# A change to a kernel

A Trainium2 kernel in Tile. Each change is traced through the code before it is run; then its result is given, and at the end why.

## The inputs

From the reference program:

~~~python
D_MODEL = 1024
BATCH = 1
SEQ = 256
DEPTH = 2
HEAD_DIM = 64
NSA_Q_HEADS = 6
NSA_KV_HEADS = 2
NSA_HPG = NSA_Q_HEADS // NSA_KV_HEADS
NSA_WIDTH = NSA_Q_HEADS * HEAD_DIM
N_BRANCH = 3
NSA_KV_COLS = N_BRANCH * 2 * NSA_KV_HEADS * HEAD_DIM
CMP_BLOCK = 32
CMP_STRIDE = 16
CMP_HIDDEN = 64
SEL_BLOCK = 64
SEL_TOP_N = 16
WINDOW = 512
FORCE_SCORE = 1.0e4
GLA_HEADS = 6
GLA_DK = 32
GLA_DV = 64
GLA_WIDTH = GLA_HEADS * GLA_DV
GLA_GATE_RANK = 16
GLA_GATE_NORM = 16.0
GLA_CHUNK = 64
POOL_WINDOWS = (2, 4, 8, 16)
POOL_GROUPS = 4
POOL_GROUP = 64
POOL_WIDTH = POOL_GROUPS * POOL_GROUP
MIX_WIDTH = NSA_WIDTH + GLA_WIDTH + POOL_WIDTH
SPLIT_SIZES = (NSA_WIDTH, NSA_KV_COLS, NSA_Q_HEADS * N_BRANCH,
               GLA_HEADS * GLA_DK, GLA_HEADS * GLA_DK, GLA_WIDTH, GLA_GATE_RANK, GLA_WIDTH,
               POOL_WIDTH)
P_IN = sum(SPLIT_SIZES)
D_FF = 4 * D_MODEL
ROPE_THETA = 500000.0
ROPE_DIM = HEAD_DIM // 4
Q_BLOCK = 128
SEL_Q_BLOCK = 32
LN_EPS = 1e-5
CONV_A = 4
def setup_inputs(seed=0):
    out = dict(first_inputs(seed))
    for name, value in second_inputs(seed + 1).items():
        if name != "x":
            out[name + "_2"] = value
    return out
def setup_inputs(seed=0):
    import zlib
    import numpy as np
    out = dict(_drawn_inputs(seed))
    spreads = {}
    factors = {'gla_b_gate': 8.0,
     'gla_norm_g': 8.0,
     'pool_scale': 8.0,
     'l0_lru_b_a_2': 39.829,
     'l0_lru_b_x_2': 8.0,
     'l0_ffn_conv_b_2': 5.399,
     'l1_ssm_conv_b_2': 7.753,
     'l1_ffn_conv_b_2': 8.0,
     'cmp_pos': 4.088}
    for name, (base, spread) in spreads.items():
        noise = np.random.default_rng([zlib.crc32(name.encode()), seed]).standard_normal(out[name].shape)
        drawn = base * np.exp(spread * noise) if base else spread * noise
        out[name] = __import__('jax').numpy.asarray(drawn.astype(out[name].dtype))
    for name, factor in factors.items():
        out[name] = (out[name] * factor).astype(out[name].dtype)
    return out
~~~

## The kernel

This version passes the check below. Parts that the changes do not touch are left out, as marked.

~~~python
from contextlib import ExitStack
import numpy as np
import concourse.bass as bass
import concourse.tile as tile
from concourse import mybir
F32 = mybir.dt.float32
F32R = mybir.dt.float32r
U32 = mybir.dt.uint32
AF = mybir.ActivationFunctionType
OP = mybir.AluOpType
AX = mybir.AxisListType
PSUM = bass.MemoryType.PSUM
# ... lines 13 to 30 left out
def _cols(v):
    return np.ascontiguousarray(np.asarray(v).reshape(-1, 128).T)
OFF = np.cumsum([0, 384, 768, 18, 192, 192, 384, 16, 384, 256])
def _w_in_groups():
    q0, kv0, gt0, gq0, gk0, gv0, gl0, og0, pu0 = OFF[:9]
    kv = lambda b, j, g: list(kv0 + ((b * 2 + j) * 2 + g) * 64 + np.arange(64))
    g_k = [c for b in range(3) for g in range(2) for c in kv(b, 0, g)]
    g_q = [q0 + (g * 3 + h) * 64 + d for h in range(3) for g in range(2) for d in range(64)]
    g_q += [gt0 + (g * 3 + h) * 3 + b for b in range(3) for h in range(3) for g in range(2)]
    g_q += list(gl0 + np.arange(16))
    g_v = [c for b in (1, 2) for g in range(2) for c in kv(b, 1, g)]
    g_gv = list(gv0 + np.arange(384))
    fm = [c for g in range(2) for c in kv(0, 1, g)]
# ... lines 44 to 49 left out
def prep1(i, add, vec):
    x = np.asarray(i["x"])[0]
    add("xT", _row_chunks(x.T, 8)[0])
    for l in range(L):
# ... lines 54 to 74 left out
        bd = np.zeros((2, 128, 128), np.float32)
        for g in range(4):
            s = (g % 2) * 64
            bd[g // 2, s:s + 64, s:s + 64] = pw[g]
        g2 = np.zeros((128, 192), np.float32)
        g2[:16] = np.asarray(i["gla_w_gate2"])[l]
        add(f"sm{l}", np.concatenate([c2, np.concatenate([pos, pos]), bd[0], bd[1], g2], 1))
        b = np.zeros((128, 3), np.float32)
        b[:64] = np.asarray(i["gla_b_gate"])[l].reshape(3, 64).T
# ... lines 84 to 88 left out
def consts1(add):
# ... lines 90 to 92 left out
    bd = np.zeros((128, 128), np.float32)
    bd[:64, :64] = bd[64:, 64:] = 1.0 / 64
    add("ones64", bd)
# ... lines 96 to 143 left out
        yield from all_(f"fupa{l}")
        yield from all_(f"fupb{l}")
        for m in range(8):
            yield f"fdna{l}", m, 1024
            if m % 2 == 0:
                yield f"fdnb{l}", m // 2, 768
class Kern:
    def __init__(self, ctx, tc, a, vecs, nvec):
        self.ctx, self.tc, self.nc, self.a, self.vecs = ctx, tc, tc.nc, a, vecs
        E = ctx.enter_context
        self.const = E(tc.tile_pool(name="const", bufs=1))
        self.wraw = E(tc.tile_pool(name="wraw", bufs=3))
        self.whl = E(tc.tile_pool(name="whl", bufs=6))
        self.pp = E(tc.tile_pool(name="pp", bufs=1, space=PSUM))
        self.gi = 0
        self.nvec = nvec
        self.epst = {}
        self.order, self.raws = weights(a), []
    def tables(self, name, behind=None):
        with self.tc.issue_after(behind.ins) if behind else ExitStack():
            self.nc.scalar.preload_act_table_set(name)
    def eps(self, v):
        if v not in self.epst:
            t = self.const.tile([128, 1], F32, name=f"c{len(self.epst)}")
            self.nc.vector.memset(t, v)
            self.epst[v] = t
        return self.epst[v]
    def cload(self, name, pool=None, eng=None):
        ap = self.a[name]
        t = (pool or self.const).tile(list(ap.shape), F32, name=name)
        (eng or self.nc.sync).dma_start(t, ap)
        return t
    def v(self, name, k=0, p=128):
        o = self.vecs[name] + k
        return self.vec[0:p, o:o + 1]
    BANKS = {"mm": 2, "a": 2, "b": 1, "c": 1, "d": 2}
    GEMM = ("mm", "mm", "a", "a", "b", "c")
    def bank(self, tag="d"):
        return self.pp.tile([128, 512], F32, tag=tag, bufs=self.BANKS[tag], name=tag)
    def mbank(self):
        return self.bank("mm")
    def gbank(self):
        self.gi += 1
        return self.bank(self.GEMM[self.gi % len(self.GEMM)])
    def wchunk(self, ap, piece=1024):
        key, out = self.ready
        assert key == (ap.tensor.name, ap.offset, piece), (key, ap.tensor.name, ap.offset, piece)
        self.advance()
        return out
    def fetch(self):
        nxt = next(self.order, None)
        if nxt:
            name, i, piece = nxt
            ap = self.a[name][i]
            n = ap.shape[-1]
            raw = self.wraw.tile([128, 2048], F32, tag="raw", name="raw")
            self.dma = self.nc.sync.dma_start(raw[:, :n], ap)
            self.raws.append(((ap.tensor.name, ap.offset, piece), raw, n, piece))
    def advance(self):
        nc = self.nc
        if not self.raws:
            return
        key, raw, n, piece = self.raws.pop(0)
        out = []
        for s in range(0, n, piece):
            h = self.whl.tile([128, 1024], F32R, tag="wh", name="wh")[:, :piece]
            l = self.whl.tile([128, 1024], F32R, tag="wl", name="wl")[:, :piece]
            nc.scalar.activation(h, raw[:, s:s + piece], AF.Copy)
            nc.vector.tensor_tensor(l, raw[:, s:s + piece], h, op=OP.subtract)
            out.append((h, l))
        self.ready = key, out
        self.fetch()
    def warm(self, n, x, behind=None):
        with self.tc.issue_after(behind.ins) if behind else ExitStack():
            d = self.bank()
            for _ in range(n):
                self.nc.tensor.matmul(d[:, 0:128], lhsT=x, rhs=x, start=True, stop=True)
    def mm3(self, out, lh, ll, rh, rl, first, last, **kw):
        mm = self.nc.tensor.matmul
# ... lines 223 to 228 stand in the diff
    def layernorm(self, pool, h, g, b, xh, xl, after=None, nd=7):
        nc = self.nc
        V, A = nc.vector, nc.scalar
        nt = lambda name: pool.tile([128, 272], F32, name=name, tag=name, bufs=1)[:, :256]
        z0 = nt("z0")
        csb = pool.tile([128, 272], F32R, name="c", tag="u", bufs=2)[:, :256]
        acc = pool.tile([128, 512], F32, name="acc2", tag="acc2", bufs=1)
        state = {}
        if xh is not None:
            gb = view(self.vec, self.vecs[g], [[1, 8], [8, 2]])
            assert self.vecs[b] == self.vecs[g] + 8
            self.split(*(x[:, :, 256:258] for x in self.X), gb)
        def first(k, y):
            if k == 0:
                V.scalar_tensor_tensor(z0, h[:, 0], ALPHA, y, op0=OP.mult, op1=OP.add)
                cp = self.bank()
                nc.tensor.matmul(cp[:, :256], lhsT=self.ones, rhs=z0, start=True, stop=True)
                A.activation(csb, cp[:, :256], AF.Copy, scale=1.0 / 128)
                V.tensor_tensor(h[:, 0], z0, csb, op=OP.subtract)
            else:
                V.scalar_tensor_tensor(h[:, k], h[:, k], ALPHA, y, op0=OP.mult, op1=OP.add)
        def shift(o):
            nc.tensor.matmul(o, lhsT=self.minus, rhs=csb, start=False, stop=True)
        def add(k, y):
            V.tensor_tensor(h[:, k], y, h[:, k], op=OP.add)
        def head():
            st = state["st"]
            m, m2, rs = nt("m"), nt("z0"), nt("rs")
            self.mrs = m, rs
            A.activation(m2, st[:, 0:256], AF.Square, scale=1.0 / D)
            V.scalar_tensor_tensor(m2, st[:, 256:512], 1.0 / D, m2, op0=OP.mult, op1=OP.subtract)
            A.activation(m, st[:, 0:256], AF.Copy, scale=1.0 / D)
            A.activation(m2, m2, AF.Ln, bias=self.eps(LN_EPS))
            A.activation(rs, m2, AF.Exp, scale=-0.5)
            for k in range(3):
                V.tensor_tensor(h[:, k], h[:, k], m, op=OP.subtract)
        def stats(k):
            if xh is not None:
                A.activation(xh[:, k], h[:, k], AF.Copy, scale=self.v(g, k))
                V.scalar_tensor_tensor(xl[:, k], h[:, k], self.v(g, k), xh[:, k], op0=OP.mult, op1=OP.subtract)
            sq = pool.tile([128, 272], F32, name="sq", tag="sq", bufs=3)[:, :256]
            A.activation(sq, h[:, k], AF.Square)
            if k == 0:
                state["sq"] = sq
            elif k == 1:
                V.tensor_tensor(acc[:, 0:256], h[:, 0], h[:, 1], op=OP.add)
                V.tensor_tensor(acc[:, 256:512], state["sq"], sq, op=OP.add)
            elif k < nd:
                V.tensor_tensor(acc[:, 0:256], acc[:, 0:256], h[:, k], op=OP.add)
                V.tensor_tensor(acc[:, 256:512], acc[:, 256:512], sq, op=OP.add)
            else:
                mm = nc.tensor.matmul
                if k == nd:
                    state["st"] = self.bank()
                    mm(state["st"], lhsT=self.ones, rhs=acc, start=True, stop=False, skip_group_check=True)
                st = state["st"]
                mm(st[:, 0:256], lhsT=self.ones, rhs=h[:, k], start=False, stop=k == 7, skip_group_check=True)
                last = mm(st[:, 256:512], lhsT=self.ones, rhs=sq, start=False, stop=k == 7, skip_group_check=True)
                if k == 7:
                    if xh is None:
                        self.warm(WARM, self.ones, last)
                    head()
        def finish():
            m, rs = self.mrs
            for k in range(8):
                V.scalar_tensor_tensor(h[:, k], h[:, k], self.v(g, k), rs, op0=OP.mult, op1=OP.mult)
                if xh is not None:
                    A.activation(xh[:, k], h[:, k], AF.Identity, bias=self.v(b, k))
                    V.scalar_tensor_tensor(xl[:, k], h[:, k], self.v(b, k), xh[:, k], op0=OP.add, op1=OP.subtract)
                else:
                    A.activation(h[:, k], h[:, k], AF.Identity, bias=self.v(b, k))
                    after(k)
                if k + 3 < 8:
                    V.tensor_tensor(h[:, k + 3], h[:, k + 3], m, op=OP.subtract)
            if xh is not None:
                for k in range(8):
                    A.activation(h[:, k], h[:, k], AF.Identity, bias=self.v(b, k))
        return first, shift, add, stats, finish
# ... lines 307 to 319 left out
        V, A = self.nc.vector, self.nc.scalar
# ... lines 321 to 327 left out
    def first_block(self, h, after, late):
        with ExitStack() as c:
# ... lines 330 to 351 left out
            self.S = self.c1.tile([64, 3, 3, 128], F32, name="S")
# ... lines 353 to 362 left out
            for l in range(L):
                with ExitStack() as c2:
                    self.p1 = c2.enter_context(tc.tile_pool(name="p1", bufs=1))
                    self.w1 = c2.enter_context(tc.tile_pool(name="w1", bufs=2))
                    finish = self.mix1(l, h, xh, xl, finish)
                with ExitStack() as c2:
                    self.p1 = c2.enter_context(tc.tile_pool(name="p1f", bufs=1))
                    self.w1 = c2.enter_context(tc.tile_pool(name="w1f", bufs=2))
                    finish = self.ffn1(l, h, xh, xl, after, finish)
            finish()
    def mix1(self, l, h, xh, xl, finish):
        nc, a, p1, w1, k1 = self.nc, self.a, self.p1, self.w1, self.k1
        mm = nc.tensor.matmul
        tr = lambda out, in_: nc.tensor.transpose(out, in_, self.ident[:in_.shape[0], :in_.shape[0]])
        V, A = nc.vector, nc.scalar
# ... lines 378 to 384 left out
        rst = p1.tile([64, 768], F32, name="rst", tag="kT")
        icnt = p1.tile([128, 512], F32, name="icnt", tag="vsb")
# ... lines 387 to 390 left out
        def stage(i):
            if l == 0:
                with self.tc.issue_after(self.dma.ins):
# ... lines 394 to 421 left out
        def behind(f, *args):
            with self.tc.issue_after(self.pe.ins):
# ... lines 424 to 444 left out
        def to_T(dst, src):
            for j in range(3):
                b = self.bank()
                for t in range(2):
                    tr(b[:, t * 128:t * 128 + 128], src[:, t, 2 * j:2 * j + 2].rearrange("p a b -> p (a b)"))
# ... lines 450 to 454 left out
        qT = p1.tile([128, 3, 256], F32, name="qT", tag="qT")
# ... lines 456 to 458 left out
        gq = p1.tile([64, 3, 256], F32, name="gq", tag="gq")
        gk = p1.tile([64, 3, 256], F32, name="gk", tag="gk")
        def ev_g(p, ps):
            s, b = self.normed(ps) if l else (ps, None)
            for i, t in enumerate((gq, gk)):
# ... lines 464 to 482 left out
        def gates():
            b = self.bank()
            for t in range(2):
                tr(b[0:16, t * 128:t * 128 + 128], gsb[:, t, 18:34])
# ... lines 487 to 494 left out
        def pool(p):
            u = up[:, p]
            s2, s4, s8 = (w1.tile([128, 512], F32, name="P", tag="P", bufs=3) for _ in range(3))
# ... lines 498 to 517 left out
        def front():
            G.extend(self.gla_front(l, gq, gk, glT, wg2, rst))
            for p in range(2):
                pool(p)
        kT = p1.tile([128, 3, 256], F32, name="kT", tag="kT")
# ... lines 523 to 528 left out
        def blocks():
            to_T(kT, ksb)
            for j, src in enumerate((kT[:, 0], vcT)):
# ... lines 532 to 554 left out
        def compressed():
            cb = self.bank()
            for g in range(2):
                mm(cb[g * 64:g * 64 + 64, 0:15], lhsT=w2[0:64], rhs=hx[0:64, g * 15:g * 15 + 15], start=True, stop=True)
            vb = self.bank()
            for g in range(2):
                mm(vb[0:96, g * 64:g * 64 + 64], lhsT=self.hxz[64:128, g], rhs=w2[64:128], start=True, stop=True)
                A.activation(self.kcb[g * 64:g * 64 + 64, g * 16:g * 16 + 15], cb[g * 64:g * 64 + 64, 0:15], AF.Copy)
            A.activation(vc, vb[0:96, 0:128], AF.Copy)
        vsb = p1.tile([128, 2, 256], F32, name="vsb", tag="vsb")
        gv = p1.tile([128, 2, 384], F32, name="gv", tag="tb")
        gos = p1.tile([128, 3, 256], F32, name="gos", tag="gos")
        tok(3, lambda t, ps: A.activation(gv[:, t], ps[:, :384], AF.Copy), {0: front, 5: lambda: to_T(qT, qsb)})
        tok(0, lambda t, ps: A.activation(ksb[:, t].rearrange("p a b -> p (a b)"), ps[:, :384], AF.Copy),
            {2: pooled, 6: lambda: self.gla_ends(gq, G)})
# ... lines 570 to 587 left out
        nsa = self.nsa(l, qT, kT, vsb, vc, sg, mh, ml)
# ... lines 589 to 592 left out
        tok(2, lambda t, ps: A.activation(vsb[:, t], ps[:, :256], AF.Copy), {0: last_gla, 2: step, 4: step, 6: step})
# ... lines 594 to 602 left out
    def gemm(self, chunks, nk, per, xh, xl, sink, shift=None, N=256, bank=None, between=None):
# ... lines 604 to 612 left out
                        if between and k in (1, 4):
                            between()
                    if m and shift:
                        shift(o)
                    sink(m, o)
                    m += 1
    def ffn1(self, l, h, xh, xl, after, finish):
        nc, a, p1, w1 = self.nc, self.a, self.p1, self.w1
        V, A = nc.vector, nc.scalar
        hh = p1.tile([128, 32, 256], F32R, name="hh", tag="hh")
        hl = p1.tile([128, 32, 256], F32R, name="hl", tag="hl")
        px = self.gemm_x(a[f"wupa{l}"])
        finish()
        def relu2(m, o, **kw):
            r = w1.tile([128, 256], F32, name="r", tag="r")
            v = w1.tile([128, 256], F32, name="v", tag="v")
            A.activation(r, o, AF.Relu, **kw)
            V.tensor_tensor(v, r, r, op=OP.mult)
            self.split(hh[:, m], hl[:, m], v)
        for m in range(4):
            t, b = self.normed(px[m])
            relu2(m, t, scale=-1.0, bias=b)
        self.gemm(a[f"wupb{l}"], 8, 2, xh, xl, lambda m, o: relu2(4 + m, o), bank=self.gbank)
        nxt = (xh, xl) if l < L - 1 else (None, None, after)
        first, shift, add, stats, finish = self.layernorm(self.nrm, h, f"ln2_g{l}", f"ln2_b{l}", *nxt)
        for m in range(8):
            o = self.gbank()[:, :256]
            for half in range(2):
                pcs = self.wchunk(a[f"wdn{l}"][m * 2 + half])
                for j in range(16):
                    k = half * 16 + j
                    wh, wl = pcs[j // 8]
                    s = slice((j % 8) * 128, (j % 8) * 128 + 128)
                    self.mm3(o, wh[:, s], wl[:, s], hh[:, k], hl[:, k], k == 0, k == 31 and not m)
            if m:
                shift(o)
            first(m, o)
            stats(m)
        return finish
    def sigm_from_neg(self, out, nx):
        A = self.nc.scalar
        A.activation(out, nx, AF.Exp)
        A.activation(out, out, AF.Ln, bias=1.0)
        A.activation(out, out, AF.Exp, scale=-1.0)
    def nsa(self, l, qT, kT, vsb, vc, sg, mh, ml):
        nc, p1, w1 = self.nc, self.p1, self.w1
        mm, V, A = nc.tensor.matmul, nc.vector, nc.scalar
        tr = lambda out, in_: nc.tensor.transpose(out, in_, self.ident)
        nm = self.k1["nmask"]
        gp = [slice(g * 64, g * 64 + 64) for g in range(2)]
        qs = [slice(t * 128, t * 128 + 128) for t in range(2)]
        state, o = {}, {}
        def compressed(t):
            P = w1.tile([128, 6, 16], F32, name="pc", tag="pc")
            sc = self.bank("b")
            for h in range(3):
                mm(sc[:, h * 32:h * 32 + 32], lhsT=qT[:, h, qs[t]], rhs=self.kcb, start=True, stop=True)
            V.scalar_tensor_tensor(P, sc[:, 0:96].rearrange("p (s n) -> p s n", n=16), 0.125,
                                   view(nm, 384 + 16 * t, [[0, 6], [1, 16]]), op0=OP.mult, op1=OP.add)
            m = w1.tile([128, 6], F32, name="cm", tag="cm")
            V.tensor_reduce(m, P, axis=AX.X, op=OP.max)
            V.tensor_scalar(m, m, -1.0e25, None, op0=OP.max)
            V.tensor_tensor(P, P, view(m, 0, [[1, 6], [0, 16]]), op=OP.subtract)
            A.activation(P, P, AF.Exp)
            V.tensor_reduce(m, P, axis=AX.X, op=OP.add)
            V.tensor_scalar(m, m, 1e-30, None, op0=OP.max)
            V.reciprocal(m, m)
            V.tensor_tensor(m, m, sg[:, t, 0:6], op=OP.mult)
            V.tensor_tensor(P, P, view(m, 0, [[1, 6], [0, 16]]), op=OP.mult)
            state["c", t] = P
        def compressed_T(t):
            ct = self.bank("b")
            tr(ct[0:96, 0:128], state["c", t].rearrange("p s n -> p (s n)"))
            for h in range(3):
                r = slice(h * 32, h * 32 + 32)
                A.activation(self.cTb[r, h], ct[r, 0:128], AF.Copy)
        def begin(t):
            o[t] = self.bank("c")
            mm(o[t][:, 0:384], lhsT=vc, rhs=self.cTb.rearrange("p h q -> p (h q)"), start=True, stop=False,
# ... lines 692 to 705 stand in the diff
                    V.tensor_tensor_reduce(P[g][:, c], sp[g][:, c], nm[:, 128 * t:128 * t + W], scale=-0.125,
                                           scalar=3.0e38, op0=OP.add, op1=OP.min, accum_out=m[:, b, g:g + 1])
                    A.activation(P[g][:, c], P[g][:, c], AF.Exp, scale=-1.0, bias=m[:, b, g:g + 1],
                                 accum_out=sm[:, b, g:g + 1])
            V.reciprocal(sm, sm)
            V.tensor_tensor(sm, sm, view(sg, t * 18 + 6 + 2 * h, [[6, 2], [1, 2]]), op=OP.mult)
            for g in range(2):
                for b in range(2):
                    c = slice(b * W, b * W + W)
                    V.tensor_scalar(P[g][:, c], P[g][:, c], sm[:, b, g:g + 1], None, op0=OP.mult)
            state[t, h] = P
# ... lines 717 to 739 stand in the diff
        scores(0, 0)
        yield
        scores(0, 1)
        yield
        compressed_T(0)
        compressed(1)
        yield
        heads = [(t, h) for t in range(2) for h in range(3)]
        for i, (t, h) in enumerate(heads):
            transposes(t, h)
            yield
            if h == 0:
                begin(t)
            outputs(t, h)
            if h == 2:
                end(t)
            if i + 2 < 6:
                scores(*heads[i + 2])
            if i == 1:
                compressed_T(1)
            yield
    def gla_front(self, l, gq, gk, glT, wg2, rst):
        nc, p1, w1, k1 = self.nc, self.p1, self.w1, self.k1
        mm, V, A = nc.tensor.matmul, nc.vector, nc.scalar
        x = p1.tile([64, 3, 256], F32, name="gx", tag="ta")
        y = p1.tile([64, 3, 256], F32, name="gy", tag="gy")
        e = p1.tile([64, 3, 256], F32, name="ge", tag="ge")
        kt = p1.tile([128, 2, 192], F32, name="gkt", tag="gkt")
        dc = p1.tile([64, 3, 4], F32, name="dc", tag="dc")
        f = lambda z: z.rearrange("p a t -> p (a t)")
        for p in range(3):
            b = self.bank()[0:64, :256]
            mm(b, lhsT=wg2[:, p * 64:p * 64 + 64], rhs=glT, start=True, stop=True)
            A.activation(x[:, p], b, AF.Identity, bias=self.v(f"bg{l}", p, 64))
        A.activation(y, x, AF.Abs)
        A.activation(y, y, AF.Exp, scale=-1.0)
        A.activation(y, y, AF.Ln, bias=1.0)
        V.scalar_tensor_tensor(x, x, 0.0, y, op0=OP.min, op1=OP.subtract)
        V.tensor_tensor_scan(f(y), rst, f(x), 0.0, op0=OP.mult, op1=OP.add)
        A.activation(e, y, AF.Exp, scale=1.0 / 16)
        V.tensor_copy(dc, view(e, 63, [[256, 3], [64, 4]]))
        V.scalar_tensor_tensor(e, gq, 32.0 ** -0.5, e, op0=OP.mult, op1=OP.mult)
        A.activation(x, y, AF.Exp, scale=-1.0 / 16)
        V.tensor_tensor(x, gk, x, op=OP.mult)
        ke = gq
        V.tensor_tensor(ke.rearrange("p a (c t) -> p (a c) t", t=64), view(y, 63, [[64, 12], [0, 64]]),
                        y.rearrange("p a (c t) -> p (a c) t", t=64), op=OP.subtract)
        A.activation(ke, ke, AF.Exp, scale=1.0 / 16)
        V.tensor_tensor(ke, gk, ke, op=OP.mult)
        return e, x, kt, dc
    def gla_ends(self, ke, G):
        b = self.bank()
        for t in range(2):
            for p in range(3):
                self.nc.tensor.transpose(b[:, t * 192 + p * 64:t * 192 + p * 64 + 64], ke[:, p, t * 128:t * 128 + 128],
                                         self.ident[0:64, 0:64])
        self.nc.scalar.activation(G[2].rearrange("p a t -> p (a t)"), b[:, 0:384], AF.Copy)
    def gla_back(self, l, G, gv, gos):
        nc, p1, w1, k1 = self.nc, self.p1, self.w1, self.k1
        mm, V, A = nc.tensor.matmul, nc.vector, nc.scalar
        qd, ki, kt, dc = G
        S = self.S
        az = self.asb
        def states():
            for n in range(3):
                b = self.bank("b" if n == 2 else "d")
                r = slice((n % 2) * 64, (n % 2) * 64 + 64)
                for p in range(3):
                    mm(b[0:64, p * 128:p * 128 + 128], lhsT=kt[r, n // 2, p * 64:p * 64 + 64],
                       rhs=gv[r, n // 2, p * 128:p * 128 + 128], start=True, stop=True)
                for i in range(2):
                    d = slice(i * 32, i * 32 + 32)
                    o = S[d, n, :, i * 64:i * 64 + 64]
                    ds = b[d, 0:384].rearrange("p (a v) -> p a v", a=3)[:, :, i * 64:i * 64 + 64]
                    if n == 0:
                        V.tensor_copy(o, ds)
                    else:
                        V.tensor_tensor(o, S[d, n - 1, :, i * 64:i * 64 + 64], view(dc[d], n, [[4, 3], [0, 64]]), op=OP.mult)
# ... lines 818 to 828 left out
        def outputs(t):
            q = slice(t * 128, t * 128 + 128)
            o = self.bank()
            for p in range(3):
                c = slice(p * 128, p * 128 + 128)
                for i in range(2):
                    h = 2 * p + i
                    mm(o[i * 64:i * 64 + 64, c], lhsT=gv[:, t, h * 64:h * 64 + 64], rhs=az[:, h], start=p == 0, stop=False,
                       skip_group_check=True)
            for p in range(3):
                for ch in range(2):
                    n = 2 * t + ch
                    if n:
                        mm(o[:, p * 128 + ch * 64:p * 128 + ch * 64 + 64], lhsT=S[:, n - 1, p], rhs=qd[:, p, n * 64:n * 64 + 64],
                           start=False, stop=ch == 1, skip_group_check=True)
# ... lines 844 to 857 left out
        on = lambda f, t: lambda: f(t)
# ... lines 859 to 862 left out
def prep2(i, add, vec):
    g = lambda n: np.asarray(i[n + "_2"])
    add("metaT", _row_chunks(g("meta_tokens").T, 8)[0])
    for l in range(2):
        for n in ("mix_pre_norm", "mix_post_norm", "ffn_pre_norm", "ffn_post_norm"):
            vec(f"{n}{l}", _cols(g(f"l{l}_{n}")))
        cw, cb = g(f"l{l}_ffn_conv_w"), g(f"l{l}_ffn_conv_b")
        for j in range(3):
            vec(f"fcw{j}{l}", _cols(cw[j]))
        vec(f"fcb{l}", _cols(cb))
# ... lines 873 to 879 left out
    q = 2048 + np.array([(kv * 8 + h) * 64 + d for h in range(8) for kv in range(2) for d in range(64)])
# ... lines 881 to 885 left out
    rows = 1024 + np.array([(kv * 8 + h) * 64 + d for h in range(8) for kv in range(2) for d in range(64)])
# ... lines 887 to 899 left out
    vec("sinkm", np.repeat(s.reshape(2, 8).T, 16, 0))
# ... lines 901 to 913 left out
    vec("dsk", np.repeat(g("l1_d_skip").reshape(16, 2).T, 64, 0))
# ... lines 915 to 919 left out
def consts2(add):
# ... lines 921 to 932 left out
    t = np.repeat(sl.reshape(2, 8).T, 16, 0)
# ... lines 934 to 940 left out
class Kern2(Kern):
    def run(self, out):
# ... lines 943 to 962 left out
        after, done = self.prenorm(h, lambda k: v2[:, w + k:w + k + 1], 0)
# ... lines 964 to 967 left out
        for l in range(2):
# ... lines 969 to 971 left out
            with ExitStack() as c2:
                self.p1 = c2.enter_context(tc.tile_pool(name=f"mx{l}", bufs=1))
                self.w1 = c2.enter_context(tc.tile_pool(name=f"mw{l}", bufs=2))
# ... lines 975 to 980 left out
            with ExitStack() as c2:
                self.p1 = c2.enter_context(tc.tile_pool(name=f"ff{l}", bufs=1))
                self.w1 = c2.enter_context(tc.tile_pool(name=f"fw{l}", bufs=2))
# ... lines 984 to 1067 left out
    def ffn2(self, l, h, rs, lo, lo2, feed):
        nc, a, p1, w1 = self.nc, self.a, self.p1, self.w1
        V, A = nc.vector, nc.scalar
# ... lines 1071 to 1102 left out
        for j in range(2, NF):
# ... lines 1104 to 1107 left out
            for wh, wl in self.wchunk(a[f"fupb{l}"][j - 2]):
                o.append(self.gbank()[:, :N])
# ... lines 1110 to 1132 left out
    def gemm8(self, chunks, xh, xl, N, sink, bank=None):
# ... lines 1134 to 1152 left out
    def conv4(self, y, o, pre, t):
        self.nc.scalar.activation(y, o, AF.Identity, scale=self.v(f"{pre}cw3", t), bias=self.v(f"{pre}cb", t))
# ... lines 1155 to 1159 left out
        V, A = nc.vector, nc.scalar
        e, w, ln = (tmp[:, i] for i in range(3))
        A.activation(e, x, AF.Abs)
        A.activation(e, e, AF.Exp, scale=-1.0)
# ... lines 1164 to 1169 left out
    def griffin(self, h, rs, feed):
        nc, a, p1, w1 = self.nc, self.a, self.p1, self.w1
        V, A, mm = nc.vector, nc.scalar, nc.tensor.matmul
# ... lines 1173 to 1179 left out
        tr = p1.tile([128, 8, T2], F32, name="ltr", tag="ltr")
# ... lines 1181 to 1189 left out
        sp = p1.tile([128, 8], F32, name="lsp")
        o = self.vecs["lam"]
        V.tensor_scalar(sp, self.vec[:, o:o + 8], -1.0, None, op0=OP.mult)
        last = self.softplus(sp, p1.tile([128, 4, 8], F32, name="lst"))
        V.tensor_scalar(sp, sp, -4.0, None, op0=OP.mult)
# ... lines 1195 to 1200 left out
        with self.tc.issue_after(self.last.ins), self.tc.issue_after(last.ins):
# ... lines 1202 to 1204 left out
        def lru_gates(k):
            ti = w1.tile([128, T2], F32, name="lti", tag="ll1", bufs=3)
            for j, dst in ((0, tr[:, k]), (1, ti)):
# ... lines 1208 to 1212 left out
            return A.activation(tt[:, k], tr[:, k], AF.Tanh, scale=sp[:, k:k + 1], bias=sp[:, k:k + 1])
        def lru(k):
            l1 = w1.tile([128, T2], F32, name="ll1", tag="ll1", bufs=3)
            A.activation(l1, tt[:, k], AF.Ln, scale=-1.0, bias=1.0)
            A.activation(tt[:, k], tt[:, k], AF.Ln, scale=-0.5, bias=self.eps(1e-37))
            V.tensor_tensor(l1, tt[:, k], l1, op=OP.subtract)
            A.activation(l1, l1, AF.Exp, scale=0.5)
            V.tensor_tensor(l1, l1, xc[:, k], op=OP.mult)
            A.activation(tr[:, k], tr[:, k], AF.Exp, scale=sp[:, k:k + 1], bias=sp[:, k:k + 1])
            V.tensor_tensor_scan(l1, tr[:, k], l1, 0.0, op0=OP.mult, op1=OP.add)
            V.tensor_tensor(l1, l1, gt[:, k], op=OP.mult)
            self.split(X[0][:, k], X[1][:, k], l1)
        def ev_x(m, o):
            self.conv4(xc[:, m], o, "l", m)
            self.last = lru_gates(m)
        self.gemm8(a["ain"][2:6], *Z, T2, ev_x, self.gbank)
        kT = p1.tile([128, T2], F32, name="akT")
        vT = p1.tile([128, T2], F32, name="avT")
        qT = p1.tile([128, 8, T2], F32, name="aqT")
        vA = p1.tile([128, 2, 128], F32, name="avA")
        vM = p1.tile([32, 128], F32, name="avM")
        vz = p1.tile([128, 32], F32, name="avz")
        nc.gpsimd.memset(vz, 0.0)
        def ev_qkv(m, o):
            if m == 0:
                A.activation(kT[0:64, 0:128], o[0:64, 144:272], AF.Copy)
                A.activation(kT[0:64, 128:256], o[0:64, 16:144], AF.Copy)
                A.activation(kT[0:64, 256:272], o[0:64, 0:16], AF.Copy)
                A.activation(kT[64:128], o[64:128], AF.Copy)
            elif m == 1:
                A.activation(vT, o, AF.Copy)
                b = self.bank()
                for j in range(2):
                    nc.tensor.transpose(b[:, j * 128:j * 128 + 128], vT[:, 16 + 128 * j:144 + 128 * j], self.ident)
                for kv in range(2):
                    kp = slice(kv * 64, kv * 64 + 64)
                    V.tensor_copy(vz[kp, kv * 16:kv * 16 + 16], vT[kp, 0:16])
                nc.tensor.transpose(b[0:32, 256:384], vz, self.ident)
                A.activation(vA.rearrange("p a b -> p (a b)"), b[:, 0:256], AF.Copy)
                A.activation(vM, b[0:32, 256:384], AF.Copy)
            else:
                A.activation(qT[:, m - 2], o, AF.Copy, scale=slope[:, 18 + m - 2:19 + m - 2])
        for c in range(5):
            self.gemm8(a["ain"][6 + c:7 + c], *Z, T2, lambda m, o: ev_qkv(2 * c + m, o), self.gbank if c < 3 else None)
            with self.tc.issue_after(self.last.ins):
                if c == 1:
                    self.tables("natural_log_exp_and_others")
                for k in range(2 * c - 2, 2 * c) if c else ():
                    lru(k)
        yb = [p1.tile([128, 8, T2], F32R, name=f"yb{i}", tag=t) for i, t in enumerate(("lxc", "ltr"))]
        qM = p1.tile([128, 8, 16], F32, name="aqM")
        V.tensor_copy(qM, qT[:, :, 0:16])
        def softmax(P, m, hs, nsk, scales):
            n = P.shape[1]
            V.tensor_tensor(m[:, 0, :, :n], m[:, 0, :, :n], hs, op=OP.mult)
            V.tensor_tensor(m[:, 0, :, :n], m[:, 0, :, :n], nsk, op=OP.min)
            V.tensor_tensor(m[:, 1, :, :n], m[:, 0, :, :n], nsk, op=OP.subtract)
            A.activation(m[:, 1, :, :n], m[:, 1, :, :n], AF.Exp)
            for i in range(n):
                for kv in range(2):
                    A.activation(P[:, i, kv], P[:, i, kv], AF.Exp, scale=scales(kv, i), bias=m[:, 0, kv, i:i + 1],
                                 accum_out=m[:, 2, kv, i:i + 1])
            V.tensor_tensor(m[:, 2, :, :n], m[:, 2, :, :n], m[:, 1, :, :n], op=OP.add)
            V.reciprocal(m[:, 2, :, :n], m[:, 2, :, :n])
            for i in range(n):
                for kv in range(2):
                    V.tensor_scalar(P[:, i, kv], P[:, i, kv], m[:, 2, kv, i:i + 1], None, op0=OP.mult)
        def scores(P, sc, b, m):
            V.tensor_tensor_reduce(P, sc, b, scale=-0.125, scalar=3.0e38, op0=OP.add, op1=OP.min, accum_out=m)
        KP = [slice(kv * 64, kv * 64 + 64) for kv in range(2)]
        def attend(blk, hb, par):
            W = 272 if blk else 144
            q0 = 16 + 128 * blk
            bt = [bias[:, 144:416], bias[:, 576:848]] if blk else [bias[:, 0:144], bias[:, 432:576]]
            keys = [slice(0 if blk else 128, 272), slice(0, W)]
            P = p1.tile([128, 4, 2, T2], F32, name="aP", tag=("az0", "az1")[par])
            P = view(P, 0, [[2 * W, 4], [W, 2], [1, W]])
            m = w1.tile([128, 3, 2, 4], F32, name="am", tag="am")
            per = 1 if blk else 2
# ... lines 1292 to 1300 stand in the diff
            hv = lambda t, o: view(t, o + hb * 4, [[8, 2], [1, 4]])
            softmax(P, m, hv(slope, 0), hv(ns, 0), lambda kv, i: -SLOPES[kv * 8 + hb * 4 + i])
            nb = 2 if blk else 1
            PM = w1.tile([32, 512], F32, name="aPM", tag="aPM")
            pm = self.bank("b")
            for i in range(4):
                nc.tensor.transpose(pm[0:32, i * 128:i * 128 + 128], view(P, (2 * i + 1) * W - 16, [[1, 32]]), self.ident)
            A.activation(PM, pm[0:32], AF.Copy)
            for i0 in range(0, 4, per):
                pt = self.bank("b")
                for i in range(per):
                    for kv in range(2):
                        for j in range(nb):
                            c = ((i * 2 + kv) * nb + j) * 128
                            k0 = kv * 16 + j * 128
                            nc.tensor.transpose(pt[:, c:c + 128], P[:, i0 + i, kv, k0:k0 + 128], self.ident)
                A.activation(view(P, 2 * i0 * W, [[1, 512]]), pt, AF.Copy)
            o = self.bank("c")
            mm(o, lhsT=vM, rhs=PM, start=True, stop=False, skip_group_check=True)
            for i in range(4):
                for j in range(nb):
                    for kv in range(2):
                        vv = vA[:, (1 - j, j)[kv] if blk else 0, KP[kv]]
                        mm(o[KP[kv], i * 128:i * 128 + 128], lhsT=vv, rhs=view(P, 2 * (i // per * per) * W + ((i % per * 2 + kv) * nb + j) * 128, [[1, 128]]),
                           start=False, stop=j == nb - 1, skip_group_check=True)
            ov = o.rearrange("p (a t) -> p a t", a=4)
            s = slice(hb * 4, hb * 4 + 4)
            self.split(yb[0][:, s, q0:q0 + 128], yb[1][:, s, q0:q0 + 128], ov)
        def attend_meta():
            P = w1.tile([128, 1, 2, 16], F32, name="aPq", tag="aPq")
            m = w1.tile([128, 3, 2, 4], F32, name="am", tag="am")
            sc = [self.bank(t) for t in ("a", "d")]
            for kv in range(2):
                mm(sc[kv][:, 0:16], lhsT=qM[KP[kv]].rearrange("p a b -> p (a b)"), rhs=kT[KP[kv], (256, 0)[kv]:(272, 16)[kv]],
                   start=True, stop=True)
            for kv in range(2):
                scores(P[:, 0, kv], sc[kv][:, 0:16], bias[:, 416:432], m[:, 0, kv, 0:1])
            hv = lambda t, o: view(t, o, [[1, 2], [1, 1]])
            softmax(P, m, hv(slope, 16), hv(ns, 16), lambda kv, i: slope[:, 26 + kv:27 + kv])
            pt = self.bank("b")
            nc.tensor.transpose(pt[0:32, 0:128], P.rearrange("p a b c -> p (a b c)"), self.ident)
            PM = w1.tile([32, 512], F32, name="aPM", tag="aPM")
            A.activation(PM[:, 0:128], pt[0:32, 0:128], AF.Copy)
            o = self.bank("c")
            mm(o[:, 0:128], lhsT=vM, rhs=PM[:, 0:128], start=True, stop=True)
            ov = o[:, 0:128].rearrange("p (a t) -> p a t", a=8)
            self.split(yb[0][:, :, 0:16], yb[1][:, :, 0:16], ov)
        with self.tc.issue_after(self.last.ins):
            for hb in range(2):
                for blk in (1, 0):
                    attend(blk, hb, 1 - blk)
            attend_meta()
        self.gemm_2(a["aoutx"], *X, T2, lambda m, o: feed(m, o, True, False))
        self.gemm8(a["aouta"], *X, T2, lambda m, o: feed(2 + m, o, True, False))
        self.gemm8(a["aoutb"], *yb, T2, lambda m, o: feed(m, o, False, True))
    def mamba(self, h, rs, feed):
        nc, a, p1, w1 = self.nc, self.a, self.p1, self.w1
        V, A, mm, tr = nc.vector, nc.scalar, nc.tensor.matmul, nc.tensor.transpose
        X = self.X
        Z = [p1.tile([128, 8, T2], F32R, name=f"sz{i}") for i in range(2)]
        lo = 14
        cut = lambda z: [x[:, :, lo:] for x in z]
        dram = self.ctx.enter_context(self.tc.tile_pool(name="scr", bufs=1, space=bass.MemoryType.DRAM))
        tri = self.cload("stri", p1)
        rst = self.cload("srst", p1)
        mh = [X, Z]
        g0 = [self.bank(t)[:, :T2] for t in ("b", "a", "a", "c", "mm")]
        self.gemm_k(a["bina"], 640, X, g0)
        na = p1.tile([128, 1], F32, name="sna")
        A.activation(na, self.v("alog"), AF.Exp)
        V.tensor_scalar(na, na, -1.0, None, op0=OP.mult)
        dt = p1.tile([128, T2], F32, name="sdt")
        V.tensor_tensor(dt, g0[0], rs, op=OP.mult)
        A.activation(dt, dt, AF.Identity, bias=self.v("dtb"))
        self.last = self.softplus(dt, w1.tile([128, 4, T2], F32, name="sst_", tag="scsb", bufs=1))
        da = p1.tile([128, T2], F32, name="sda")
        cs = p1.tile([128, T2], F32, name="scs")
        V.tensor_scalar(da, dt, na, None, op0=OP.mult)
        V.tensor_tensor_scan(cs, rst, da, 0.0, op0=OP.mult, op1=OP.add)
# ... lines 1380 to 1389 left out
        for c in range(2):
            tr(b[:, c * 64:c * 64 + 64], cs[0:64, 16 + 128 * c:144 + 128 * c], self.ident[0:64, 0:64])
        tr(b[0:16, 128:192], cs[0:64, 0:16], self.ident[0:64, 0:64])
# ... lines 1393 to 1406 left out
        def silu(dst, x):
            with self.tc.issue_after(self.last.ins):
                self.silus.append(A.activation(dst, x, AF.Silu))
# ... lines 1410 to 1420 left out
        def decays(g):
# ... lines 1422 to 1426 left out
            with self.tc.issue_after(self.last.ins if g == 1 else self.silus[-1].ins):
# ... lines 1428 to 1434 left out
                W = w1.tile([128, 2, 4, 128], F32, name="sW", tag="sW")
                W0 = w1.tile([16, 4, 16], F32, name="sW0", tag="sW0")
                for c in range(2):
                    for i in range(4):
                        A.activation(W[:, c, i], csb[:, i, 16 + 128 * c:144 + 128 * c], AF.Relu, scale=-1.0,
# ... lines 1440 to 1442 left out
                A.activation(W, W, AF.Exp, scale=-1.0)
# ... lines 1444 to 1446 left out
            self.decay.append((W, W0, e2))
        NORM = range(4, 12)
        def group(g):
# ... lines 1450 to 1481 left out
            for n in STEPS if g < 7 else LAST:
                slots.setdefault(6 * g + 6 + n, []).append(stages)
# ... lines 1484 to 1486 left out
        def step(n):
            with self.tc.issue_after(self.pe.ins):
                for stages in slots.get(n, ()):
                    next(stages, None)
        def ssd(g, B, C, x, zz, yb, W, W0, e2):
            cb = self.bank("b")
            for c in range(2):
                s = slice(16 + 128 * c, 144 + 128 * c)
                mm(cb[:, c * 128:c * 128 + 128], lhsT=B[:, s], rhs=C[:, s], start=True, stop=True)
            mm(cb[0:16, 256:272], lhsT=B[:, 0:16], rhs=C[:, 0:16], start=True, stop=True)
            cm = w1.tile([128, 272], F32, name="scm", tag="scm", bufs=1)
            V.tensor_tensor(cm[:, 0:256].rearrange("p (c l) -> p c l", c=2), cb[:, 0:256].rearrange("p (c l) -> p c l", c=2),
                            view(tri, 0, [[0, 2], [1, 128]]), op=OP.mult)
            V.tensor_tensor(cm[0:16, 256:272], cb[0:16, 256:272], tri[0:16, 0:16], op=OP.mult)
            V.tensor_tensor(W, W, view(cm, 0, [[128, 2], [0, 4], [1, 128]]), op=OP.mult)
# ... lines 1502 to 1504 left out
            for c in range(2):
                for j in range(2):
                    tr(xt[:, c * 256 + j * 128:c * 256 + j * 128 + 128], x[:, j, 16 + 128 * c:144 + 128 * c], self.ident)
# ... lines 1508 to 1513 left out
            for j in range(2):
                tr(xt0[0:16, j * 128:j * 128 + 128], x[:, j, 0:16], self.ident)
            tr(xt0[0:16, 256:384], B[:, 0:16], self.ident)
            tr(xt0[:, 384:512], B[:, 16:144], self.ident)
# ... lines 1518 to 1542 left out
            for q in range(2):
                for c in range(2):
                    for e in range(2):
                        mm(yd[e * 64:e * 64 + 64, q * 256 + c * 128:q * 256 + c * 128 + 128],
                           lhsT=xd[:, c, 2 * q + e], rhs=W[:, c, 2 * q + e], start=True, stop=True)
# ... lines 1548 to 1594 left out
def _pack(i):
# ... lines 1596 to 1598 left out
    for prep, consts, name in ((prep1, consts1, "vec1"), (prep2, consts2, "vec2")):
        parts, n = [], [0]
        def vec(name, v):
            vecs[name] = n[0]
            parts.append(np.asarray(v))
# ... lines 1604 to 1607 left out
        nvec.append(n[0])
# ... lines 1609 to 1625 left out
~~~

## The check

Each version is built for the chip and then run in the instruction-level simulator with its race detector on. The run must end, and the outputs must be finite and agree with the reference within bounds. A version can fail by a data race, a semaphore race, a deadlock, NaN or inf, wrong values, a read of memory that it has not written, or a refusal by the build. The simulator fills memory that was never written with NaN and refuses most reads of bytes that still belong to an earlier tile. Tile gives a tile its slot at its first write; tiles of one tag take their slots in the order in which the code first writes them, while other ready work may be reordered; a deadlock over slots is found when the kernel is built. The race detector takes semaphore waits and drains, with what follows from them, as order. Queue order serves between TensorE's matmuls and transposes, except in the row-tile case below; on another engine it does not order a compute instruction's write after an earlier compute instruction's read, whatever the distance. It also counts as data races, when nothing orders them, two engines on one PSUM bank and 32-partition quadrant, reads included; two matmuls from different row tiles of one tiling mode into one bank and quadrant; and two Pool instructions in which different Q7 cores both read or both write the same 16 partitions, the cores being counted from each operand's start partition. A wait on an engine's compute instruction covers its earlier compute instructions. Most reads of SBUF or PSUM bytes last written under another tensor's name are refused, padding included.

## Change 1, to the kernel above

~~~diff
--- before.py
+++ after.py
@@ -223,6 +223,9 @@
         mm(out, lhsT=lh, rhs=rh, start=first, stop=False, **kw)
         mm(out, lhsT=lh, rhs=rl, start=False, stop=False, **kw)
         self.pe = mm(out, lhsT=ll, rhs=rh, start=False, stop=last, **kw)
+    def pair(self, f):
+        with self.tc.issue_after(f(1).ins):
+            f(0)
     def split(self, xh, xl, x):
         self.nc.scalar.activation(xh, x, AF.Copy)
         self.nc.vector.tensor_tensor(xl, x, xh, op=OP.subtract)
@@ -692,14 +695,15 @@
                skip_group_check=True)
         def scores(t, h):
             W = 128 * (t + 1)
-            sp = [self.bank(x) for x in ("a", "d")]
+            sp = [self.bank(x) for x in ("a", "d")] if t else [self.bank()]
+            sp = [sp[g % len(sp)][:, g * 2 * W * (1 - t):][:, :2 * W] for g in range(2)]
             P = (w1.tile([128, 512], F32, name="P", tag="P", bufs=3),
                  p1.tile([128, 512], F32, name="Pg", tag=f"tb{(h + t) % 2}"))
             m = w1.tile([128, 2, 2], F32, name="m2", tag="m2", bufs=4)
             sm = w1.tile([128, 2, 2], F32, name="s2", tag="s2", bufs=4)
             for b in range(2):
-                for g in range(2):
-                    mm(sp[g][:, b * W:b * W + W], lhsT=qT[gp[g], h, qs[t]], rhs=kT[gp[g], 1 + b, 0:W], start=True, stop=True)
+                self.pair(lambda g: mm(sp[g][:, b * W:b * W + W], lhsT=qT[gp[g], h, qs[t]], rhs=kT[gp[g], 1 + b, 0:W],
+                                       start=True, stop=True))
             for b in range(2):
                 for g in range(2):
                     c = slice(b * W, b * W + W)
@@ -717,23 +721,30 @@
         def transposes(t, h):
             W, nb = 128 * (t + 1), 2 * (t + 1)
             P, PT = state[t, h], []
-            pt = self.bank("b")
-            for g in range(2):
-                if g and t:
-                    pt = self.bank("d")
-                o = g * 2 * W * (1 - t)
-                for j in range(nb):
-                    tr(pt[:, o + j * 128:o + j * 128 + 128], P[g][:, j * 128:j * 128 + 128])
-                PT.append(p1.tile([128, 512], F32, name="PT", tag=("gq", "gk")[g]))
-                A.activation(PT[g][:, :2 * W], pt[:, o:o + 2 * W], AF.Copy)
+            if t == 0:
+                pt = self.bank("b")
+                for g in range(2):
+                    for j in range(2):
+                        tr(pt[:, g * 256 + j * 128:g * 256 + j * 128 + 128], P[g][:, j * 128:j * 128 + 128])
+                T = p1.tile([128, 512], F32, name="PT", tag=("gq", "gk")[h % 2])
+                A.activation(T, pt, AF.Copy)
+                PT = [T[:, 0:256], T[:, 256:512]]
+            else:
+                for g in range(2):
+                    pt = self.bank("bd"[g])
+                    for j in range(nb):
+                        tr(pt[:, j * 128:j * 128 + 128], P[g][:, j * 128:j * 128 + 128])
+                    PT.append(p1.tile([128, 512], F32, name="PT", tag=("gq", "gk")[g]))
+                    A.activation(PT[g], pt, AF.Copy)
             state[t, h] = PT
         def outputs(t, h):
             nb, PT = 2 * (t + 1), state[t, h]
             for j in range(nb):
                 b, kb = j // (t + 1), j % (t + 1)
-                for g in range(2):
-                    mm(o[t][gp[g], h * 128:h * 128 + 128], lhsT=vsb[:, kb, b * 128 + g * 64:b * 128 + g * 64 + 64],
-                       rhs=PT[g][:, j * 128:j * 128 + 128], start=False, stop=j == nb - 1, skip_group_check=True)
+                self.pair(lambda g: mm(o[t][gp[g], h * 128:h * 128 + 128],
+                                       lhsT=vsb[:, kb, b * 128 + g * 64:b * 128 + g * 64 + 64],
+                                       rhs=PT[g][:, j * 128:j * 128 + 128], start=False, stop=j == nb - 1,
+                                       skip_group_check=True))
         def end(t):
             self.split(mh[:, 5:8, qs[t]], ml[:, 5:8, qs[t]], o[t][:, 0:384].rearrange("p (h q) -> p h q", h=3))
         compressed(0)
@@ -1292,9 +1303,8 @@
             for i0 in range(0, 4, per):
                 sc = [self.bank(t) for t in ("a", "d")]
                 for i in range(per):
-                    for kv in range(2):
-                        mm(sc[kv][:, i * W:i * W + W], lhsT=qT[KP[kv], hb * 4 + i0 + i, q0:q0 + 128],
-                           rhs=kT[KP[kv], keys[kv]], start=True, stop=True)
+                    self.pair(lambda kv: mm(sc[kv][:, i * W:i * W + W], lhsT=qT[KP[kv], hb * 4 + i0 + i, q0:q0 + 128],
+                                            rhs=kT[KP[kv], keys[kv]], start=True, stop=True))
                 for i in range(per):
                     for kv in range(2):
                         scores(P[:, i0 + i, kv], sc[kv][:, i * W:i * W + W], bt[kv], m[:, 0, kv, i0 + i:i0 + i + 1])
~~~

### Trace

1. The diff, hunk by hunk.
- Hunk 1 adds `pair(f)`: it traces `f(1)`, then `f(0)` under `tc.issue_after(f(1).ins)`. No buffer of its own.
- Hunk 2, `nsa.scores`: for t = 0 one PSUM tile `self.bank()` (tag "d") replaces the two of tags "a" and "d"; `sp[g]` becomes a column slice; the score matmuls go through `pair`.
- Hunk 3, `transposes`: for t = 0 one `T` tile [128, 512] under tag `("gq", "gk")[h % 2]` and one whole-bank copy; for t = 1 banks "b" and "d" through `"bd"[g]`.
- Hunk 3, `outputs`: the matmuls into `o[t]` (tag "c") go through `pair`.
- Hunk 4, `attend`: the score matmuls into `sc[kv]` (tags "a", "d") go through `pair`.

2. `pair`. `f(1).ins` is evaluated on entry to the `with`, so the g = 1 matmul is traced first. The edge from `issue_after` is a NoSync edge: it fixes the place in the TensorE queue and adds no semaphore wait. The lambdas run at once, so `b`, `j`, `kb` and `i` hold the values of the current trip. A `with` on `issue_after` inside another one occurs in `griffin`, where `attend` runs under `issue_after(self.last.ins)`; each new edge points from a later-traced matmul to an earlier one, so no cycle forms.

3. Slices in `scores`. The line is `sp[g % len(sp)][:, g * 2 * W * (1 - t):][:, :2 * W]`.
- t = 0: W = 128, `len(sp)` = 1. g = 0 takes columns 0:256, g = 1 columns 256:512, both of the same tile.
- t = 1: W = 256, `len(sp)` = 2, offset 0. g = 0 takes all 512 columns of "a", g = 1 all 512 of "d".
All slices lie inside the 512 fp32 columns of a bank, and the later reads `sp[g][:, c]` with `c = slice(b * W, b * W + W)` hit the columns the matmuls write.

4. The score matmuls for t = 0, run by hand. `lhsT=qT[gp[g], h, qs[t]]`, `rhs=kT[gp[g], 1 + b, 0:W]`, with `gp[0]` = 0:64 and `gp[1]` = 64:128. The contraction is 64 rows; the output has 128 partitions, so all four quadrants are written.
- `scores(0, 0)`, b = 0: g = 1, operands from partition 64, writes columns 256:384; then g = 0, operands from partition 0, writes columns 0:128.
- b = 1: g = 1 writes 384:512, g = 0 writes 128:256.
- `scores(0, 1)` and `scores(0, 2)` repeat this on the next "d" slot.
The Trainium skill, "TensorE: Matmul & The Clock Gate", states that the row of the tile position follows the partition where `lhsT` and `rhs` start. So g = 0 is the row tile at 0 and g = 1 the row tile at 64, of one tiling mode (64 rows, 128 columns).

5. Are two row tiles writing one bank and quadrant without order? In the passing code the tiles were kept apart by `[self.bank(x) for x in ("a", "d")]`, one bank for each g. Now both land in one bank, on partitions 0:128. The Trainium skill, "PSUM — Partial Sum Buffer", states that different row tiles may not access the same bank at the same time, that software has to synchronise them, and that disjoint columns of a bank do not avoid a collision. Between these two matmuls there is only queue order: the edge from `pair` carries no wait, the column ranges are disjoint so no data dependency links them, and Tile gives two TensorE instructions on one bank queue order only. The check states that queue order does not serve across row tiles. The two matmuls read the same `qT` and `kT` tiles, and any wait the second carries is on producers on other engines, issued before either matmul, so it cannot follow from the completion of the first. The pair in `scores(0, 0)`, b = 0, is a data race on every schedule.

6. Accumulation flags in the shared bank. Each of the four matmuls has `start=True, stop=True`; each clears the bank's written-bits and overwrites its own 128 columns. Nothing accumulates afterwards, so the values would be right. The readers of the bank are the `V.tensor_tensor_reduce` calls only, one engine, waiting on TensorE through Tile's bank tracking.

7. PSUM slots. Tag "d" has `bufs` 2. For t = 0 `scores` takes one "d" tile as before and no longer takes an "a" tile. For t = 1 `transposes` takes "b" then "d", as the old `if g and t` branch did. Demand on slots does not rise, so no new slot deadlock comes from here. With `pair` the "d" tile is first written before the "a" tile; these are different tags, and each is released by VectorE reads of what those matmuls write.

8. `transposes` for t = 0. Four transposes fill `pt` columns 0:128, 128:256, 256:384, 384:512 from `P[g][:, 0:256]`, which `scores` wrote for b = 0, 1. `A.activation(T, pt, AF.Copy)` reads all 512 columns, all written. `outputs` reads `PT[g][:, j * 128:j * 128 + 128]` for j = 0, 1, inside the 256-column views. The transposes use 128 rows, so no row tiling arises.

9. Tags "gq" and "gk". A PT tile is 2048 bytes per partition, the same shape as before and below the 3072 bytes of `gq` [64, 3, 256]. The order of tiles: (0,0) gq, (0,1) gk, (0,2) gq, then each t = 1 head takes both. `outputs(t, h)` is traced before `transposes` of the next head, so every slot's reader precedes the next writer. (1,0) needs gq free from (0,2) and gk free from (0,1); both are read by matmuls already traced. Release of the original `gq` and `gk` depends on lines left out; the first gq request stands where it stood, and the first gk request comes later than before.

10. `transposes` for t = 1. nb = 4, so `pt` is written over 0:512 and `A.activation(PT[g], pt, AF.Copy)` reads written columns only.

11. `outputs`. `lhsT=vsb[:, kb, ...]` spans 128 rows; the outputs `o[t][gp[g], ...]` are partitions 0:64 and 64:128, column tiles on different quadrants. All have `start=False` after `begin`, whose matmul with `start=True` writes columns 0:384. Swapping g changes no sum, since the two write disjoint partitions.

12. `attend`. The operands start at partitions 0 and 64, again two row tiles, but `sc = [self.bank(t) for t in ("a", "d")]` is untouched: kv = 0 writes "a", kv = 1 writes "d". With blk = 0, per = 2, W = 144, columns 0:288 of each bank come from a single row tile. Two live tiles hold two banks, which closes this place.

13. Weighing. Space does not grow, operands are legal, and no unwritten byte is read. The one fault found is in step 5: row tiles 0 and 64 writing one "d" bank on all four quadrants with queue order alone, first at `scores(0, 0)` of layer 0, certain on every schedule. A refusal by the builder over this is not shown by any printed line. The forecast is a data race of the PSUM bank kind.

Verdict before the run: it fails with a data race (chance of passing: 4 in 100).

### Result

The version failed with a data race.

~~~text
PsumBankConflict: PSUM bank conflict (core 0): PE WRITE(d_1025) and the earlier PE WRITE(d_1025) both use PSUM bank 1, partitions 0-31, and nothing orders them: the earlier instruction is PE instruction #497 and engine PE is only synchronized with PE instructions through #468. PSUM collision: two Tensor Engine matmuls from different row tiles (stationary operands at SBUF partitions 64 and 0, tiling mode 64x128) write the same PSUM bank quadrant (partitions 0-127 and 0-127) without ordering. The PE array runs different row tiles of one tiling mode concurrently; on trn2 this is NRT error 1004 (PSUM_COLLISION) at 4 or more fp32 columns per matmul and silently wrong sums at 1-2 columns.
Prior Instruction I-1030 :  PE Matmult wait:S[Activation_49]>=90 out=[dt.float32@d_1025_set+256:[[512, 128], [1, 128]]] in=[dt.float32@kT_429_set+49408:[[768, 64], [1, 128]], dt.float32@qT_275_set+49152:[[768, 64], [1, 128]]] start_tensor_calc=True stop_tensor_calc=True tile_size=(64, 128) tile_position=(64, 0) 
Current Instruction I-1031 :  PE Matmult out=[dt.float32@d_1025_set:[[512, 128], [1, 128]]] in=[dt.float32@kT_429_set+256:[[768, 64], [1, 128]], dt.float32@qT_275_set:[[768, 64], [1, 128]]] start_tensor_calc=True stop_tensor_calc=True tile_size=(64, 128) tile_position=(0, 0) 
~~~

## Trying a fix

Step 5 found this fault: I-1030 (row tile 64) and I-1031 (row tile 0) are the first `pair` of `scores(0, 0)`, both in `d_1025`. A repair must give each row tile its own bank at t = 0; `attend` already does.

~~~diff
--- before.py
+++ after.py
@@ -696,6 +696,5 @@
         def scores(t, h):
             W = 128 * (t + 1)
-            sp = [self.bank(x) for x in ("a", "d")] if t else [self.bank()]
-            sp = [sp[g % len(sp)][:, g * 2 * W * (1 - t):][:, :2 * W] for g in range(2)]
+            sp = [self.bank(x) for x in ("a", "d")]
             P = (w1.tile([128, 512], F32, name="P", tag="P", bufs=3),
                  p1.tile([128, 512], F32, name="Pg", tag=f"tb{(h + t) % 2}"))
~~~

Both matmuls of a `scores` pair now write different live tiles, "a" and "d", so no bank sees both row tiles. The tile demand returns to that of the passing kernel; `pair`, the merged t = 0 copy and the alternating tags stay. What remains is a second fault hidden so far: the "gq" and "gk" slots used once per head, or an order from `pair` that clashes with left-out lines. Both look sound as printed. Chance of passing: 90 in 100.

The patched version passed the check.

The run confirms that a bank for each `g` clears the conflict; the patched version was not run on a chip. It cures the fault with no wait of its own between the two matmuls, gives up the shared t = 0 score bank, and shows no other place to mend. The cause's "must give each row tile its own bank" is too strong: a semaphore wait between the two would also do. The merged t = 0 copy and the `pair` calls passed together, not tested alone.

## Why change 1 failed

The deciding rule stands in the message and in the Trainium skill, "PSUM — Partial Sum Buffer": different row tiles may not access one bank at once, and software must synchronise them. Before the change, `[self.bank(x) for x in ("a", "d")]` protected these lines, with one bank for each `g`.

A chip would be harmed when the two matmuls overlap: the skill reports error 1004 at 4 or more fp32 columns, and these write 128 (not run).

The trace in hindsight. Step 5 decided it, on the slices of step 3 and the row tiles of step 4; all three hold. The operand offsets in the message (`qT` 49152 and 0, `kT` 49408 and 256, at 768 elements per partition) give t = 0, h = 0 and b = 0, as step 5 forecast; the layer is not named. Step 9 rested on left-out lines for the release of `gq` and `gk`; the patched version keeps the changed `transposes`, so that doubt closes for the check. The doubt of step 13 is settled: the builder did not refuse. No second fault was named; `pair` in `outputs` and `attend` stands in the patched version.

To carry over. When a change packs two matmul outputs into one PSUM tile, compare the start partitions of their `lhsT` and `rhs`: different row tiles of one tiling mode writing the same quadrants need separate banks, or a semaphore wait or drain that orders the two matmuls. Disjoint columns and an `issue_after` edge do not supply that order.
